# Raw-weight prefetch slots for the last layer, and re-pacing of the precomputed weight sums across layers 0 to 2

A Trainium2 kernel in Tile, reviewed for correctness before it was run.

## The reference

~~~python
import jax, jax.numpy as jnp
from jax import lax
import numpy as np
D_MODEL = 1024
BATCH = 1
SEQ = 256
DEPTH = 4
N_MIXERS = 3
EPS = 1e-6
CHUNK = 128
A_WIDTH = 2 * D_MODEL
A_GROUPS = 8
A_GROUP_DIM = A_WIDTH // A_GROUPS
HEAD_DIM = 128
B_HEADS = D_MODEL // HEAD_DIM
B_PATTERNS = ((128, 1), (512, 4), (2048, 16))
N_B_GROUPS = len(B_PATTERNS)
B_WIDTH = B_HEADS * HEAD_DIM
B_IN_WIDTH = 3 * N_B_GROUPS * B_WIDTH + B_WIDTH
ROPE_DIM = HEAD_DIM // 4
ROPE_THETA = 500000.0
POOL_SIZES = (2, 4, 8, 16)
N_POOL = len(POOL_SIZES)
C_WIDTH = 2 * D_MODEL
C_GROUP = C_WIDTH // N_POOL
N_A = (DEPTH + 2) // 3
N_B = (DEPTH + 1) // 3
N_C = DEPTH // 3
kernel_name = "hybrid_gmlp_dilated_attn_pool_interleaved"
def rms_norm(x, g):
    xf = x.astype(jnp.float32)
    y = xf * lax.rsqrt(jnp.mean(xf * xf, axis=-1, keepdims=True) + EPS)
    return (y * g.astype(jnp.float32)).astype(x.dtype)
def rotary_tables(seq_len):
    half = ROPE_DIM // 2
    inv_freq = jnp.power(jnp.float32(ROPE_THETA), -jnp.arange(half, dtype=jnp.float32) / half)
    ang = jnp.arange(seq_len, dtype=jnp.float32)[:, None] * inv_freq[None, :]
    return jnp.cos(ang)[None, :, None, :], jnp.sin(ang)[None, :, None, :]
def apply_partial_rotary(x, cos, sin):
    half = ROPE_DIM // 2
    x1 = x[..., :half].astype(jnp.float32)
    x2 = x[..., half:ROPE_DIM].astype(jnp.float32)
    rot = jnp.concatenate([x1 * cos - x2 * sin, x2 * cos + x1 * sin], axis=-1)
    return jnp.concatenate([rot.astype(x.dtype), x[..., ROPE_DIM:]], axis=-1)
def dilated_window_attention(q, k, v, span, dilation):
    bsz, S, H, hd = q.shape
    blk = span
    L = S // dilation
    nb = -(-L // blk)
    Lp = nb * blk
    def to_blocks(t):
        t = t.reshape(bsz, L, dilation, H, hd).transpose(0, 2, 1, 3, 4)
        t = jnp.pad(t, ((0, 0), (0, 0), (0, Lp - L), (0, 0), (0, 0)))
        return t.reshape(bsz, dilation, nb, blk, H, hd)
    def with_prev(t):
        prev = jnp.pad(t, ((0, 0), (0, 0), (1, 0), (0, 0), (0, 0), (0, 0)))[:, :, :-1]
        return jnp.concatenate([prev, t], axis=3)
    qb = to_blocks(q).astype(jnp.float32)
    kk = with_prev(to_blocks(k)).astype(jnp.float32)
    vv = with_prev(to_blocks(v)).astype(jnp.float32)
    scores = jnp.einsum('brnqhd,brnkhd->brnhqk', qb, kk) * (1.0 / np.sqrt(hd)).astype(np.float32)
    qi = jnp.arange(blk)[:, None]
    ki = jnp.arange(2 * blk)[None, :]
    dist = blk + qi - ki
    band = (dist >= 0) & (dist <= span)
    has_prev = (jnp.arange(nb) > 0)[:, None, None] | (ki >= blk)[None]
    mask = band[None] & has_prev
    scores = jnp.where(mask[None, None, :, None], scores, -jnp.inf)
    lse = jax.nn.logsumexp(scores, axis=-1)
    p = jnp.exp(scores - lse[..., None])
    o = jnp.einsum('brnhqk,brnkhd->brnqhd', p, vv)
    o = o.reshape(bsz, dilation, Lp, H, hd)[:, :, :L].transpose(0, 2, 1, 3, 4).reshape(bsz, S, H, hd)
    lse = lse.transpose(0, 1, 2, 4, 3).reshape(bsz, dilation, Lp, H)[:, :, :L]
    lse = lse.transpose(0, 2, 1, 3).reshape(bsz, S, H)
    return o, lse
def mixer_a(h, w_in, v_gain, w_s, b_s, w_out):
    bsz, S, _ = h.shape
    proj = h @ w_in
    u = proj[..., :A_WIDTH]
    v = rms_norm(proj[..., A_WIDTH:2 * A_WIDTH], v_gain)
    z = proj[..., 2 * A_WIDTH:]
    nc = S // CHUNK
    v = v.reshape(bsz, nc, CHUNK, A_GROUPS, A_GROUP_DIM)
    causal = jnp.tril(jnp.ones((CHUNK, CHUNK), dtype=bool))
    ws = jnp.where(causal[None], w_s, jnp.zeros_like(w_s))
    mixed = jnp.einsum('gij,bcjgd->bcigd', ws, v) + b_s.T[None, None, :, :, None]
    mixed = mixed.reshape(bsz, S, A_WIDTH)
    y = u * mixed * jax.nn.silu(z)
    return y @ w_out
def mixer_b(h, w_in, q_gain, k_gain, w_out):
    bsz, S, _ = h.shape
    proj = h @ w_in
    n_qkv = 3 * N_B_GROUPS * B_WIDTH
    qkv = proj[..., :n_qkv].reshape(bsz, S, 3, N_B_GROUPS, B_HEADS, HEAD_DIM)
    z = proj[..., n_qkv:]
    cos, sin = rotary_tables(S)
    outs, lses = [], []
    for g, (window, dilation) in enumerate(B_PATTERNS):
        q = apply_partial_rotary(rms_norm(qkv[:, :, 0, g], q_gain[g]), cos, sin)
        k = apply_partial_rotary(rms_norm(qkv[:, :, 1, g], k_gain[g]), cos, sin)
        o, lse = dilated_window_attention(q, k, qkv[:, :, 2, g], window // dilation, dilation)
        outs.append(o)
        lses.append(lse)
    wgt = jax.nn.softmax(jnp.stack(lses), axis=0)
    o = jnp.einsum('gbsh,gbshd->bshd', wgt, jnp.stack(outs))
    y = o.reshape(bsz, S, B_WIDTH).astype(h.dtype) * jax.nn.silu(z)
    return y @ w_out
def causal_mean(x, window):
    S = x.shape[1]
    c = jnp.cumsum(x.astype(jnp.float32), axis=1)
    c_prev = jnp.pad(c, ((0, 0), (window, 0), (0, 0)))[:, :S]
    cnt = jnp.minimum(jnp.arange(S) + 1, window).astype(jnp.float32)
    return ((c - c_prev) / cnt[None, :, None]).astype(x.dtype)
def mixer_c(h, w_in, w_grp, scale, w_out):
    bsz, S, _ = h.shape
    proj = h @ w_in
    xc = proj[..., :C_WIDTH].reshape(bsz, S, N_POOL, C_GROUP)
    z = proj[..., C_WIDTH:]
    pooled = jnp.stack([causal_mean(xc[:, :, g], w) for g, w in enumerate(POOL_SIZES)], axis=2)
    mixed = jnp.einsum('bsgc,gcd->bsgd', pooled - xc, w_grp).reshape(bsz, S, C_WIDTH) * scale
    y = mixed * jax.nn.silu(z)
    return y @ w_out
def setup_inputs(seed: int = 0) -> dict:
    key = jax.random.key(seed)
    ks = jax.random.split(key, 16)
    f32 = jnp.float32
    def nrm(k, shape, fan_in):
        return jax.random.normal(k, shape, f32) * (fan_in ** -0.5)
    def gain(k, shape):
        return 1.0 + 0.1 * jax.random.normal(k, shape, f32)
    return {
        "x": jax.random.normal(ks[0], (BATCH, SEQ, D_MODEL), f32),
        "norm_gain": gain(ks[1], (DEPTH, D_MODEL)),
        "a_w_in": nrm(ks[2], (N_A, D_MODEL, 3 * A_WIDTH), D_MODEL),
        "a_v_gain": gain(ks[3], (N_A, A_WIDTH)),
        "a_w_s": nrm(ks[4], (N_A, A_GROUPS, CHUNK, CHUNK), CHUNK),
        "a_b_s": gain(ks[5], (N_A, A_GROUPS, CHUNK)),
        "a_w_out": nrm(ks[6], (N_A, A_WIDTH, D_MODEL), A_WIDTH),
        "b_w_in": nrm(ks[7], (N_B, D_MODEL, B_IN_WIDTH), D_MODEL),
        "b_q_gain": gain(ks[8], (N_B, N_B_GROUPS, HEAD_DIM)),
        "b_k_gain": gain(ks[9], (N_B, N_B_GROUPS, HEAD_DIM)),
        "b_w_out": nrm(ks[10], (N_B, B_WIDTH, D_MODEL), B_WIDTH),
        "c_w_in": nrm(ks[11], (N_C, D_MODEL, 2 * C_WIDTH), D_MODEL),
        "c_w_grp": nrm(ks[12], (N_C, N_POOL, C_GROUP, C_GROUP), C_GROUP),
        "c_scale": gain(ks[13], (N_C, C_WIDTH)),
        "c_w_out": nrm(ks[14], (N_C, C_WIDTH, D_MODEL), C_WIDTH),
    }
def reference(x, norm_gain, a_w_in, a_v_gain, a_w_s, a_b_s, a_w_out,
              b_w_in, b_q_gain, b_k_gain, b_w_out,
              c_w_in, c_w_grp, c_scale, c_w_out):
    for i in range(DEPTH):
        kind, j = i % N_MIXERS, i // N_MIXERS
        h = rms_norm(x, norm_gain[i])
        if kind == 0:
            y = mixer_a(h, a_w_in[j], a_v_gain[j], a_w_s[j], a_b_s[j], a_w_out[j])
        elif kind == 1:
            y = mixer_b(h, b_w_in[j], b_q_gain[j], b_k_gain[j], b_w_out[j])
        else:
            y = mixer_c(h, c_w_in[j], c_w_grp[j], c_scale[j], c_w_out[j])
        x = x + y.astype(x.dtype)
    return x
_drawn_inputs = setup_inputs
def setup_inputs(seed=0):
    import zlib
    import numpy as np
    out = dict(_drawn_inputs(seed))
    spreads = {}
    factors = {'b_q_gain': 6.576, 'b_k_gain': 5.769}
    for name, (base, spread) in spreads.items():
        noise = np.random.default_rng([zlib.crc32(name.encode()), seed]).standard_normal(out[name].shape)
        drawn = base * np.exp(spread * noise) if base else spread * noise
        out[name] = __import__('jax').numpy.asarray(drawn.astype(out[name].dtype))
    for name, factor in factors.items():
        out[name] = (out[name] * factor).astype(out[name].dtype)
    return out
~~~

## The kernel before

This version passed the check below.

Parts that the change does not touch are left out, as marked.

~~~python
import math
import numpy as np
import concourse.bass as bass
import concourse.tile as tile
from concourse import mybir
from concourse._compat import with_exitstack
from concourse.masks import make_identity
F32 = mybir.dt.float32
F32R = mybir.dt.float32r
BF16 = mybir.dt.bfloat16
AF = mybir.ActivationFunctionType
ALU = mybir.AluOpType
PSUM = bass.MemoryType.PSUM
P = 128
D = 1024
S = 256
KT = D // P
HALF = 512
DEPTH = 4
EPS = 1e-6
HD = 128
NHEAD = 8
NG = 3
DILATIONS = (1, 4, 16)
SPAN = 128
ROPE = 32
POOLS = (2, 4, 8, 16)
C_ORDER = (3, 2, 1, 0)
PAD = 16
SCALE = 1.0 / math.sqrt(HD)
NEG = -1.0e30
UNIT = 1024
RAW_BUFS = 4
W_BUFS = 7
AHEAD = 5
TAIL = 4
MIX_LAG = 4
LAST_LAG = 1
LAST_AHEAD = 3
WARM = 13
SEVEN = (1, 3)
FIRST_PARTS = 5
@with_exitstack
def hybrid_trunk_kernel(ctx, tc, x, wts, norm_gainT, a_v_gain, a_wsT, a_bsT, b_gl, b_gv, c_scaleT,
                        masks, rope, rcnt, out):
    nc = tc.nc
    n_units = wts.shape[0]
    cp = ctx.enter_context(tc.tile_pool(name="cp", bufs=1))
    wp = ctx.enter_context(tc.tile_pool(name="wp", bufs=1))
    ps = ctx.enter_context(tc.tile_pool(name="ps", bufs=1, space=PSUM))
    dp = ctx.enter_context(tc.tile_pool(name="dp", bufs=1, space=bass.MemoryType.DRAM))
    def pp(name):
        return ps.tile([P, HALF], F32, tag="pp", name=name, bufs=4)
    def trp(name):
        return ps.tile([P, HALF], F32, tag="tr", name=name, bufs=1)
    def atp(name):
        return ps.tile([P, HALF], F32, tag="at", name=name, bufs=3)
    def tiny(n, name, tag="t"):
        return cp.tile([P, n], F32, tag=f"{tag}{n}", name=name, bufs=8)
    def pair(pool, shape, tag, name, bufs):
        return (pool.tile(shape, F32R, tag=tag + "h", name=name + "h", bufs=bufs),
                pool.tile(shape, F32R, tag=tag + "l", name=name + "l", bufs=bufs))
    def mm3(out_ap, lh, rh, start, stop):
        nc.tensor.matmul(out_ap, lh[0], rh[0], start=start, stop=False, skip_group_check=True)
# ... lines 65 to 71 left out
    now = [0]
    rms_due = [None]
    def spawn(gen, delay=0):
        if delay == 0:
# ... lines 76 to 80 left out
    def tick():
        now[0] += 1
        if rms_due[0] and rms_due[0][0] <= now[0]:
            rms_due[0][1]()
            rms_due[0] = None
        for e in list(tasks):
            if e[0] <= now[0]:
                try:
                    e[0] = now[0] + next(e[1])
                except StopIteration:
                    tasks.remove(e)
    done = set()
    def need(key):
        n = 0
        while key not in done:
            tick()
            n += 1
            assert n < 1000, (key, sorted(map(str, done)), [(e[1].__name__, e[1].gi_frame.f_lineno) for e in tasks])
    raws = []
    units = []
    used = [0]
    loaded = [0]
    split = [0]
    seq = list(range(n_units))
    sums = {(n, j): dp.tile([4, P, UNIT], F32, name=f"sums{n}{j}") for n in SEVEN for j in range(2)}
    def seven_units(n):
        return n_units - 48 + 8 * n
    for n in reversed(SEVEN):
        z = seven_units(n)
        seq[z:z + 8] = [e[j] for e in (((n, 0, 0), (n, 0, 1)), (z, z + 1), (z + 6, z + 7), ((n, 3, 0), (n, 3, 1)),
                                       (z + 2, z + 3), ((n, 2, 0), (n, 2, 1)), ((n, 1, 0), (n, 1, 1)))
                        for j in range(2)]
    n_seq = len(seq)
    def load_units(n):
        while loaded[0] < min(n, n_seq):
            i = loaded[0]
            raw = wp.tile([P, 2, HALF], F32, tag="wr", name=f"wr{i}", bufs=RAW_BUFS)
            src = sums[seq[i][0], seq[i][2]][seq[i][1]] if isinstance(seq[i], tuple) else wts[seq[i]]
            nc.sync.dma_start(raw, src.rearrange("p (k n) -> p k n", n=HALF))
            raws.append(raw)
            loaded[0] += 1
    def sums_of_quarters(parts):
        for n, j, c in parts:
            z = seven_units(n) + j
            cs = slice(c * 256, (c + 1) * 256)
            q = cp.tile([P, 4, 256], F32, tag="xs", name=f"qs{n}{j}{c}", bufs=1)
            nc.sync.dma_start(q, wts[z:z + 8:2][:, :, cs].rearrange("i p c -> p i c"))
            yield 6
            for a, b in ((0, 2), (2, 3), (3, 0), (1, 3)):
                nc.vector.tensor_tensor(q[:, a], q[:, a], q[:, b], op=ALU.add)
            yield 3
            nc.sync.dma_start(sums[n, j][:, :, cs].rearrange("i p c -> p i c"), q)
            yield 4
    lowered = [0]
    def split_hi(n):
        while split[0] < min(n, n_seq):
            u = split[0]
            load_units(u + 1)
            hi, lo = pair(wp, [P, 2, HALF], "w", f"w{u}", W_BUFS)
            hi_of(hi, raws[u])
            units.append((hi, lo))
            split[0] += 1
    def split_units(n):
        split_hi(n)
        while lowered[0] < min(n, n_seq):
            u = lowered[0]
            lo_of(units[u][1], raws[u], units[u][0])
            lowered[0] += 1
            load_units(u + 1 + RAW_BUFS)
    def next_unit():
        u = used[0]
        used[0] += 1
        split_units(u + 1)
        return units[u]
    def step(i, ahead=AHEAD, due=True):
        if due:
            tick()
        if i % 2 == 0:
            split_hi(used[0] + ahead)
        else:
            split_units(used[0] + ahead)
    xx = cp.tile([P, 2, D], F32, tag="x", name="x")
    xt = [xx[:, t] for t in range(2)]
    ident = cp.tile([P, P], F32, tag="ident", name="ident")
    m05_row = cp.tile([P, 32], F32, tag="m05", name="m05")
    junk = cp.tile([P, HALF + 32], BF16, tag="junk", name="junk")[:, :HALF]
    hT = cp.tile([P, 2 * KT * S + 16], F32R, tag="hT", name="hT")
    gT = cp.tile([P, DEPTH, KT], F32, tag="gT", name="gT")
    kc_first = cp.tile([P, 3 * D], F32, tag="kc", name="kc0")
    def load_x(k0, k1):
        nc.sync.dma_start(xx[:, :, k0 * P:k1 * P], x.rearrange("(t p) c -> p t c", p=P)[:, :, k0 * P:k1 * P])
    raws.append(wp.tile([P, 2, HALF], F32, tag="wr", name="wr0", bufs=RAW_BUFS))
    loaded[0] += 1
    first_unit = wts[0].rearrange("p (k n) -> p k n", n=HALF)
    nc.scalar.dma_start(raws[0][:, 0], first_unit[:, 0])
    nc.scalar.dma_start(gT, norm_gainT)
    load_x(0, 2)
    nc.sync.dma_start(raws[0][:, 1], first_unit[:, 1])
    load_x(2, 4)
    load_units(2)
    load_x(4, 8)
    load_units(RAW_BUFS)
    nc.sync.dma_start(kc_first[:, :HALF], a_v_gain[0:1, :HALF].partition_broadcast(P))
    make_identity(nc, ident)
    m05 = m05_row[:, :4]
    nc.gpsimd.memset(m05_row[:, :8], -0.5)
    r_rows = [m05_row[:, 8 * t + 8:8 * t + 9] for t in range(2)]
    def late(layer):
        return layer == 0
    r_tok = [None, None]
    def h_parts(layer):
        o = 16 if layer in (0, DEPTH - 1) else 0
        return [hT[:, o + i * KT * S:o + (i + 1) * KT * S].rearrange("p (k s) -> p k s", s=S) for i in range(2)]
    hcur = [None, None]
    warm = atp("warm")
    for _ in range(WARM):
# ... lines 197 to 201 left out
    def norm_rms(layer, t, ss):
        ms = tiny(1, f"ms{layer}{t}")
        nc.vector.scalar_tensor_tensor(ms, ss[:, 0:1], EPS, ss[:, 1:2], op0=ALU.add, op1=ALU.add)
        r = r_rows[t] if late(layer) else tiny(1, f"r{layer}{t}")
        r_tok[t] = r
        nc.gpsimd.tensor_tensor(r, ms, m05[:, 0:1], op=ALU.pow)
        return r
    def norm_scale(layer, t, r):
        if late(layer):
            return xt[t].rearrange("p (n c) -> p n c", c=HALF)
        xs = cp.tile([P, 2, HALF], F32, tag="xs", name=f"xs{layer}{t}", bufs=1)
        for n in range(2):
            nc.vector.tensor_scalar(xs[:, n], xt[t][:, n * HALF:(n + 1) * HALF], r[:, 0:1], None, op0=ALU.mult)
        return xs
    def h_turn(layer, t, n, xs, bank):
        pt = bank(f"hp{layer}{t}{n}").rearrange("p (k c) -> p k c", c=P)
        for k in range(4):
            nc.tensor.transpose(pt[:, k], xs[:, n, k * P:(k + 1) * P], ident)
        return pt
    def h_high(layer, t, k, pt):
        nc.scalar.activation(h_parts(layer)[0][:, k, t * P:(t + 1) * P], pt[:, k % 4], AF.Copy,
                             scale=gT[:, layer, k:k + 1])
    def h_low(layer, t, k, pt):
        hTh, hTl = (a[:, k, t * P:(t + 1) * P] for a in h_parts(layer))
        nc.vector.scalar_tensor_tensor(hTl, pt[:, k % 4], gT[:, layer, k:k + 1], hTh.bitcast(F32), op0=ALU.mult,
                                       op1=ALU.subtract)
    def norm_transpose(layer, t, xs):
        pts = [h_turn(layer, t, n, xs, trp if n else atp) for n in range(2)]
        for k in range(KT):
            h_high(layer, t, k, pts[k // 4])
# ... lines 232 to 235 left out
    def norm_task(layer, t, ss):
        r = norm_rms(layer, t, ss[t])
        yield 1
        xs = norm_scale(layer, t, r)
        yield 3 - t
        for i in norm_transpose(layer, t, xs):
            if t == 0 and i == KT + 1:
                yield 1
            if t == 0 and i == KT + 3:
                spawn(norm_task(layer, 1, ss))
        done.add(("h", layer, t))
# ... lines 247 to 249 left out
    def h_all(k):
        return hcur[0][:, k, :], hcur[1][:, k, :]
    def proj_tok(name, skew=None):
        o = [pp(f"{name}_{t}") for t in range(2)]
        if skew is not None:
            ws = [next_unit() for j in range(4)]
            for t in range(2):
# ... lines 257 to 273 left out
    def proj_first(name):
# ... lines 275 to 277 left out
        def turn(u):
            pts[u] = (trp if u == 3 else atp)(f"hp0{u}").rearrange("p (k t c) -> p k t c", t=2, c=P)
            for t in range(2):
                for k in range(2):
                    nc.tensor.transpose(pts[u][:, k, t], xt[t][:, (2 * u + k) * P:(2 * u + k + 1) * P], ident)
        def part(k):
            return pts[k // 2][:, k % 2].rearrange("p t c -> p (t c)"), gT[:, 0, k:k + 1]
        def high(k):
            pt, g = part(k)
            nc.scalar.activation(hh[:, k], pt, AF.Copy, scale=g)
        def low(k):
            pt, g = part(k)
            nc.vector.scalar_tensor_tensor(hl[:, k], pt, g, hh[:, k].bitcast(F32), op0=ALU.mult, op1=ALU.subtract)
        def w_pair(u):
            units.append(pair(wp, [P, 2, HALF], "w", f"w{u}", W_BUFS))
            split[0] += 1
        def w_high(u, kk):
            hi_of(units[u][0][:, kk], raws[u][:, kk])
        def w_low(u, kk):
            lo_of(units[u][1][:, kk], raws[u][:, kk], units[u][0][:, kk])
            if kk:
                lowered[0] += 1
                load_units(u + 1 + RAW_BUFS)
        def products(k):
            wh, wl = (a[:, k % 2] for a in units[k // 2])
            for t in range(2):
                for i, h in enumerate(h_t(k, t)):
                    nc.tensor.matmul(o[t], h, wh, start=k == 0 and i == 0, stop=False, skip_group_check=True)
            for t in range(2):
                nc.tensor.matmul(o[t], h_t(k, t)[0], wl, start=False, stop=k == KT - 1, skip_group_check=True)
        turn(0)
        turn(1)
        w_pair(0)
        high(0)
        high(1)
        low(0)
        low(1)
        for kk in range(2):
            w_high(0, kk)
            w_low(0, kk)
        products(0)
        products(1)
        turn(2)
        high(2)
        high(3)
# ... lines 323 to 359 left out
    def proj_feat(name):
        o = [pp(f"{name}_{i}") for i in range(2)]
        for j in range(4):
            w = next_unit()
            for kk in range(2):
                k = 2 * j + kk
                for c in range(4):
                    sl = slice(c * P, (c + 1) * P)
                    mm3(o[c // 2][:, (c % 2) * S:(c % 2 + 1) * S], (w[0][:, kk, sl], w[1][:, kk, sl]),
                        h_all(k), k == 0 and c % 2 == 0, k == KT - 1)
                step(kk)
        return o
    def proj_out(layer, nkt, yT):
        acc = [[pp(f"wo{layer}_{t}{n}") for n in range(2)] for t in range(2)]
        jt = (nkt - TAIL) // 2
        for j in range(jt):
            for n in range(2):
                w = next_unit()
                for kk in range(2):
                    k = 2 * j + kk
                    for t in range(2):
                        mm3(acc[t][n], yT(k, t), (w[0][:, kk], w[1][:, kk]), k == 0, False)
                    step(kk, AHEAD if nkt == 16 else LAST_AHEAD)
        tail = [(j, n, next_unit()) for j in range(jt, nkt // 2) for n in range(2)]
        if nkt == 16:
            tail.sort(key=lambda e: e[1])
        ss = [tiny(2, f"ss{layer}_{t}") for t in range(2)]
        for t in range(2):
            for i, (j, n, w) in enumerate(tail):
                for kk in range(2):
                    k = 2 * j + kk
                    mm3(acc[t][n], yT(k, t), (w[0][:, kk], w[1][:, kk]), False, k == nkt - 1)
                if t == 0 and nkt == 16 and i == 0:
                    split_units(used[0] + 3)
                if t == 0 and nkt != 16 and i == 2:
                    split_units(used[0] + 1)
                    split_hi(used[0] + 3)
                if t == 1 and i == 0:
                    split_units(used[0] + 4)
                if j == nkt // 2 - 1:
# ... lines 400 to 403 left out
                    elif t == 0:
                        half_ss(t, n, ss[t])
                if layer < DEPTH - 1 and i == 3:
                    if t == 0:
                        split_units(used[0] + 2)
                        spawn(norm_task(layer + 1, 0, ss))
                        split_units(used[0] + 3)
                    else:
                        for n in range(2):
                            half_ss(1, n, ss[1])
                tick()
    def load_a(layer, j):
        kc = kc_first if layer == 0 else cp.tile([P, 3 * D], F32, tag="kc", name=f"kc{layer}")
        wsT = kc[:, 2 * D:].rearrange("p (g c) -> p g c", c=P)
        n0 = HALF if layer == 0 else 0
        nc.gpsimd.dma_start(kc[:, n0:2 * D], a_v_gain[j:j + 1, n0:].partition_broadcast(P))
        nc.gpsimd.dma_start(wsT, a_wsT[j])
        bsT = cp.tile([P, 24], F32, tag="bs", name=f"bs{layer}")[:, :8]
        nc.gpsimd.dma_start(bsT, a_bsT[:, j])
        for g in range(8):
            nc.gpsimd.affine_select(out=wsT[:, g], in_=wsT[:, g], pattern=[[1, P]], compare_op=ALU.is_ge,
                                    fill=0.0, base=0, channel_multiplier=-1)
        return kc, wsT, bsT
    def layer_a(layer, consts, pl, mid):
        hcur[:] = h_parts(layer)
        first = proj_first(f"v{layer}0") if layer == 0 else None
        kc, wsT, bsT = consts()
        def tmp(tag, name, bufs):
            return pl.tile([P, HALF], F32, tag=tag, name=name, bufs=bufs)
        vs = [tiny(8, f"vs{layer}{t}")[:, :4] for t in range(2)]
        v = []
        wsr = []
        def v_task(n, o):
            vh, vl = pair(pl, [P, 2, HALF], "v", f"v{layer}{n}", 5)
            v.append((vh, vl))
            vv = [tmp("vv", f"vv{layer}{n}{t}", 2) for t in range(2)]
            for t in range(2):
                nc.scalar.activation(junk, o[t], AF.Square, scale=r_tok[t][:, 0:1] if late(layer) else 1.0,
                                     accum_out=vs[t][:, n:n + 1])
                nc.vector.tensor_tensor(vv[t], o[t], kc[:, n * HALF:(n + 1) * HALF], op=ALU.mult)
            yield 1
            for t in range(2):
                hi_of(vh[:, t], vv[t])
            yield 1
            for t in range(2):
                lo_of(vl[:, t], vv[t], vh[:, t])
            done.add(("v", layer, n))
            if n < 3:
# ... lines 452 to 469 left out
                nc.scalar.activation(wh, wsT, AF.Copy, scale=rs[t][:, 0:1])
                yield 1
                nc.vector.scalar_tensor_tensor(wl, wsT, rs[t][:, 0:1], wh.bitcast(F32), op0=ALU.mult,
                                               op1=ALU.subtract)
                wsr.append((wh, wl))
            done.add(("wsr", layer))
            mid()
        yT = []
        mxs = {}
        def mix_task(n):
            while ("wsr", layer) not in done or ("v", layer, n) not in done:
                yield 1
            mxs[n] = []
            for t in range(2):
                mx = atp(f"mx{layer}{n}{t}")
                for gg in range(2):
                    g = 2 * n + gg
                    sl = slice(gg * 256, (gg + 1) * 256)
                    mm3(mx[:, sl], (wsr[t][0][:, g], wsr[t][1][:, g]),
                        (v[n][0][:, t, sl], v[n][1][:, t, sl]), True, True)
                mxs[n].append(mx)
            done.add(("mx", layer, n))
        def y_task(n, up, us):
            while ("mx", layer, n) not in done:
                yield 1
            yh, yl = pair(pl, [P, 4, S], "v", f"y{layer}{n}", 5)
            yT.append((yh, yl))
            ys = []
            for t in range(2):
                y = tmp("yy", f"yy{layer}{n}{t}", 2)
                if late(layer):
                    nc.vector.scalar_tensor_tensor(us[t], up[t], r_tok[t][:, 0:1], us[t], op0=ALU.mult, op1=ALU.mult)
                else:
                    nc.vector.tensor_tensor(us[t], up[t], us[t], op=ALU.mult)
                for gg in range(2):
                    sl = slice(gg * 256, (gg + 1) * 256)
                    nc.vector.scalar_tensor_tensor(y[:, sl], mxs[n][t][:, sl], bsT[:, 2 * n + gg:2 * n + gg + 1],
                                                   us[t][:, sl], op0=ALU.add, op1=ALU.mult)
                ys.append(y)
            yield 2
            for t in range(2):
                sl = slice(t * P, (t + 1) * P)
                pt = trp(f"yp{layer}{n}{t}").rearrange("p (k c) -> p k c", c=P)
                for k in range(4):
                    nc.tensor.transpose(pt[:, k], ys[t][:, k * P:(k + 1) * P], ident)
                hi_of(yh[:, :, sl], pt)
                yield 1
                lo_of(yl[:, :, sl], pt, yh[:, :, sl])
                if t == 0:
                    yield 1
            done.add(("y", layer, n))
        if layer == DEPTH - 1:
            smh, sml = pair(pl, [P, 4, 4, P], "sm", f"sm{layer}", 1)
        def sums_task():
            q = {}
            for k, t in ((1, 1), (0, 1), (0, 0), (1, 0)):
                d = q[k, t] = tmp("sz", f"sq{layer}{k}{t}", 4).rearrange("p (k c) -> p k c", c=P)
                hh, hl = (a[:, 4 * k:4 * k + 4, t * P:(t + 1) * P].bitcast(F32) for a in hcur)
                nc.vector.tensor_tensor(d, hh, hl, op=ALU.add)
                yield 1
            a11, a12, a21, a22 = q[0, 0], q[1, 0], q[0, 1], q[1, 1]
            for i, (d, a, b, op) in enumerate(((a22, a21, a22, ALU.subtract), (a21, a11, a21, ALU.subtract),
# ... lines 532 to 539 left out
        def seven_products(n):
# ... lines 541 to 543 left out
            def product(o, a, first):
                for j in range(2):
                    w = next_unit()
                    for kk in range(2):
                        k = 2 * j + kk
                        mm3(o, a(k), (w[0][:, kk], w[1][:, kk]), first and k == 0, k == 3)
                        step(kk, due=kk == 1)
            def minus(o, name):
# ... lines 552 to 570 left out
            spawn(keep_task("n2", minus, xb), 1)
            yb = pp(f"yb{layer}{n}")
            product(yb, lambda k: h_t(4 + k, 0), True)
            z0, u0 = r["p1"], r["n2"]
            def first_task():
                nc.vector.tensor_tensor(z0, yb, z0, op=ALU.add)
                nc.scalar.activation(z0, z0, AF.Silu)
                yield 1
                nc.vector.tensor_tensor(u0, zb, u0, op=ALU.add)
            spawn(first_task(), 1)
            spawn(mix_task(n), 2)
            product(xb, sm(S_A11_A21), False)
            spawn(keep_task("n3", minus, xb), 1)
            wb = pp(f"wb{layer}{n}")
            product(wb, lambda k: h_t(4 + k, 1), True)
            z1, u1 = r["n3"], r["q5"]
            def second_task():
                nc.vector.tensor_tensor(u1, u1, z1, op=ALU.add)
                nc.vector.tensor_tensor(z1, wb, z1, op=ALU.subtract)
                nc.scalar.activation(z1, z1, AF.Silu)
                yield 1
            spawn(second_task(), 1)
            spawn(y_task(n, (u0, u1), (z0, z1)), 2)
        for n in range(4):
            spawn(v_task(n, first if first and n == 0 else
                         proj_tok(f"v{layer}{n}", skew=layer if n == 0 else None)))
            if layer == DEPTH - 1 and n == 0:
                spawn(sums_task(), 4)
        if layer == 0:
            spawn(sums_of_quarters(parts[:FIRST_PARTS]))
        for n in range(4):
            if layer == DEPTH - 1 and n in SEVEN:
                seven_products(n)
                continue
            zp = proj_tok(f"z{layer}{n}")
            us = []
            for t in range(2):
                sz = tmp("sz", f"sz{layer}{n}{t}", 4)
                nc.scalar.activation(sz, zp[t], AF.Silu, scale=r_tok[t][:, 0:1] if late(layer) else 1.0)
                us.append(sz)
            spawn(mix_task(n), 4)
            spawn(y_task(n, proj_tok(f"u{layer}{n}"), us))
        def get(k, t):
            need(("y", layer, k // 4))
            sl = slice(t * P, (t + 1) * P)
            return yT[k // 4][0][:, k % 4, sl], yT[k // 4][1][:, k % 4, sl]
        proj_out(layer, 16, get)
    def load_b():
        kc = cp.tile([P, 3 * D], F32, tag="kc", name="kcb")
        n = NG * 2 * ROPE
        gl = kc[:, :2 * n]
        nc.gpsimd.dma_start(gl, b_gl.partition_broadcast(P))
# ... lines 623 to 626 left out
        gv = cp.tile([P, 2 * NG], F32, tag="gv", name="gv")
# ... lines 628 to 637 left out
    def layer_b(layer, consts, pl):
# ... lines 639 to 644 left out
        def qk_task(hp, g, o):
# ... lines 646 to 649 left out
            qn = [pl.tile([P, 4, HD], F32, tag="qn", name=f"qn{hp}{g}{t}", bufs=2) for t in range(2)]
# ... lines 651 to 661 left out
            def rotate(t):
                ra = pl.tile([P, 4, ROPE], F32, tag="ra", name=f"ra{hp}{g}{t}", bufs=1)
                rb = pl.tile([P, 4, ROPE], F32, tag="rb", name=f"rb{hp}{g}{t}", bufs=1)
# ... lines 665 to 672 left out
                nc.vector.tensor_tensor(qn[t][:, :, :ROPE], ra, rb, op=ALU.add)
            pts = [None, None]
            def transpose(t):
                pts[t] = trp(f"qt{hp}{g}{t}").rearrange("p (h c) -> p h c", c=P)
# ... lines 677 to 681 left out
            def low(t):
                for a in range(2):
                    d = (slice(None), slice(2 * a, 2 * a + 2), slice(t * P, (t + 1) * P))
                    nc.vector.scalar_tensor_tensor(ql[d], pts[t][:, 2 * a:2 * a + 2], gv[:, 2 * g + a:2 * g + a + 1],
                                                   qh[d].bitcast(F32), op0=ALU.mult, op1=ALU.subtract)
# ... lines 687 to 689 left out
            yield 3
            assert rms_due[0] is None
            scale(0)
            yield 1
# ... lines 694 to 708 left out
        def score_task(hp, h):
            p0 = pl.tile([P, NG, P], F32, tag="p0", name=f"p0{hp}{h}", bufs=2)
            p1 = pl.tile([P, NG, S], F32, tag="p1", name=f"p1{hp}{h}", bufs=2)
# ... lines 712 to 729 left out
            nc.vector.tensor_tensor_reduce(f0, s0[:, :NG * P], m0, 1.0, -3.0e38, op0=ALU.add, op1=ALU.max,
                                           accum_out=mx[0])
            nc.vector.tensor_scalar(nb[0], mx[0], -SCALE, None, op0=ALU.mult)
            nc.scalar.activation(f0, f0, AF.Exp, bias=nb[0][:, 0:1], scale=SCALE, accum_out=l[0])
            yield 1
            nc.vector.tensor_tensor_reduce(f1[:, :2 * S], s1[0], m1[:, :2 * S], 1.0, -3.0e38,
                                           op0=ALU.add, op1=ALU.max, accum_out=mx[1])
            nc.vector.tensor_tensor_reduce(f1[:, 2 * S:], s1[1][:, :S], m1[:, 2 * S:], 1.0, mx[1][:, 0:1],
                                           op0=ALU.add, op1=ALU.max, accum_out=mx[2])
            nc.vector.tensor_scalar(nb[1], mx[2], -SCALE, None, op0=ALU.mult)
            nc.scalar.activation(f1, f1, AF.Exp, bias=nb[1][:, 0:1], scale=SCALE, accum_out=l[1])
            yield 2
# ... lines 742 to 748 left out
        def mix_task(hp, vals, szT):
# ... lines 750 to 776 left out
            def product(ci):
                pt, th, tl, c, off = pts[ci]
                for (h, g, kt), c0 in zip(chunks[ci], off):
                    w = S if kt == 0 else P
                    mm3(o[:, (h + 1) * S - w:(h + 1) * S], val(g, kt, h), (th[:, c0:c0 + w], tl[:, c0:c0 + w]),
                        g == 0 and kt == 0, (h, g, kt) in ends)
            yh, yl = pair(pl, [P, 2, S], "yb", f"yb{hp}", 4)
            yT.append((yh, yl))
            def gated(h):
# ... lines 786 to 789 left out
                lo_of(yl[:, h], szT[:, sl], yh[:, h])
            nch = len(chunks)
            for i in range(nch + 2):
                if i >= 2:
                    while ("v", hp) not in done or ("v2", hp) not in done:
                        yield 1
                    product(i - 2)
                if i < nch:
                    while any(("p", hp, h) not in done for h, _, _ in chunks[i]):
                        yield 1
                    transpose(i)
# ... lines 801 to 807 left out
        def val_task(hp, o, vh, vl):
            for t in range(2):
                hi_of(vh[:, t], o[t])
            yield 1
            for t in range(2):
                lo_of(vl[:, t], o[t], vh[:, t])
            done.add(("v", hp))
        def val2_task(hp, vp, v2h, v2l):
            fl = "p t c -> p (t c)"
            hi_of(v2h.rearrange(fl), vp)
            yield 1
            lo_of(v2l.rearrange(fl), vp, v2h.rearrange(fl))
            done.add(("v2", hp))
        def gate(b):
            zp = proj_feat(f"bz{b}")
            for i in range(2):
                nc.scalar.activation(szT[:, 2 * b + i], zp[i], AF.Silu)
        szT = pl.tile([P, 4, HALF], F32, name="szT")
        for hp in range(NHEAD // 2):
            for g in range(NG):
                spawn(qk_task(hp, g, proj_tok(f"qk{hp}{g}", skew=layer if hp == 0 and g == 0 else None)))
                if hp == 0 and g == 0:
                    spawn(sums_of_quarters(parts[FIRST_PARTS:]))
                    gate(0)
                    gate(1)
            o = proj_tok(f"v01{hp}")
            vh, vl = pair(pl, [P, 2, HALF], "v01", f"v01{hp}", 1)
            spawn(val_task(hp, o, vh, vl))
            vp = pp(f"v2p{hp}")
            for j in range(2):
                w = [a.rearrange("p a b -> p (a b)") for a in next_unit()]
                for kk in range(4):
                    k = 4 * j + kk
                    ws = [a[:, kk * 256:(kk + 1) * 256] for a in w]
                    for t in range(2):
                        mm3(vp[:, t * 256:(t + 1) * 256], h_t(k, t), ws, k == 0 and t == 0, k == KT - 1)
                    if kk % 2:
                        step(kk // 2)
            v2h, v2l = pair(pl, [P, 2, 256], "v2", f"v2{hp}", 1)
            spawn(val2_task(hp, vp, v2h, v2l))
            spawn(mix_task(hp, (vh, vl, v2h, v2l), szT[:, hp]), LAST_LAG if hp == NHEAD // 2 - 1 else MIX_LAG)
        def get(k, t):
            need(("yb", k // 2))
            sl = slice(t * P, (t + 1) * P)
            return yT[k // 2][0][:, k % 2, sl], yT[k // 2][1][:, k % 2, sl]
        proj_out(layer, 8, get)
    def layer_c(layer, pl):
        hcur[:] = h_parts(layer)
        csc = pl.tile([P, 32], F32, name="csc")[:, :16]
        nc.gpsimd.dma_start(csc, c_scaleT)
        rcn = pl.tile([P, 4, PAD], F32, name="rcn")
        nc.gpsimd.dma_start(rcn, rcnt)
        def tmp(tag, name, bufs):
            return pl.tile([P, HALF], F32, tag=tag, name=name, bufs=bufs)
        def padded(tag, name, bufs):
            return pl.tile([P, 2, PAD + S], F32, tag=tag, name=name, bufs=bufs)
# ... lines 864 to 887 left out
        def pool_task(g, xp):
# ... lines 889 to 896 left out
            for i in range(2):
                cur, lag = xc[i], 1
                while lag < w:
                    nx = padded("nx", f"nx{g}{i}{lag}", 3)
                    lo = 2 * lag - 1
# ... lines 902 to 905 left out
                d = pl.tile([P, 2, S], F32, tag="cdd", name=f"cdd{g}{i}", bufs=2)
                nc.vector.scalar_tensor_tensor(d, cur[:, :, PAD:], 1.0 / w, xc[i][:, :, PAD:], op0=ALU.mult,
                                               op1=ALU.subtract)
                e = pl.tile([P, 2, PAD], F32, tag="ce", name=f"ce{g}{i}", bufs=2)[:, :, :w - 1]
# ... lines 910 to 916 left out
        def group(g):
# ... lines 918 to 920 left out
            for j in range(2):
                w = next_unit()
                for kk in range(2):
                    k = 2 * j + kk
                    for c in range(4):
                        sl = slice(c * P, (c + 1) * P)
                        mm3(o[c // 2][:, (c % 2) * S:(c % 2 + 1) * S], (w[0][:, kk, sl], w[1][:, kk, sl]),
                            (dh[:, k], dl[:, k]), k == 0 and c % 2 == 0, k == 3)
                    step(kk)
            need(("sz", g))
            spawn(group_task(g, o))
        def group_task(g, o):
            yh, yl = pair(pl, [P, 4, S], "cy", f"cy{g}", 4)
            yT[g] = (yh, yl)
            ys = []
            for i in range(2):
                y = pl.tile([P, 2, S], F32, tag="cyy", name=f"cyy{g}{i}", bufs=2)
                for a in range(2):
                    c = 4 * g + 2 * i + a
                    nc.vector.scalar_tensor_tensor(y[:, a], o[i][:, a * S:(a + 1) * S], csc[:, c:c + 1],
                                                   szs[g][i][:, a * S:(a + 1) * S], op0=ALU.mult, op1=ALU.mult)
                ys.append(y)
            yield 1
            for i in range(2):
                hi_of(yh[:, 2 * i:2 * i + 2], ys[i])
            yield 1
            for i in range(2):
                lo_of(yl[:, 2 * i:2 * i + 2], ys[i], yh[:, 2 * i:2 * i + 2])
            done.add(("cy", g))
        a, b, c, d = C_ORDER
        spawn(gate_tok(a, proj_tok(f"cz{a}", skew=layer)))
        spawn(gate_feat(b, proj_feat(f"cz{b}")))
        spawn(pool_task(a, proj_feat(f"cx{a}")))
        spawn(pool_task(b, proj_feat(f"cx{b}")))
        spawn(pool_task(c, proj_feat(f"cx{c}")))
        group(a)
        spawn(gate_feat(c, proj_feat(f"cz{c}")))
        group(b)
        spawn(pool_task(d, proj_feat(f"cx{d}")))
        group(c)
        spawn(gate_feat(d, proj_feat(f"cz{d}")))
        group(d)
        def get(k, t):
            need(("cy", C_ORDER[k // 4]))
            yh, yl = yT[C_ORDER[k // 4]]
            sl = slice(t * P, (t + 1) * P)
            return yh[:, k % 4, sl], yl[:, k % 4, sl]
        proj_out(layer, 16, get)
    box = {}
    parts = [(n, j, c) for n in SEVEN for j in range(2) for c in range(4)]
    def after_ws():
        spawn(load_b())
    with tc.tile_pool(name="L0", bufs=1, reuse_waits="tile") as pl:
        layer_a(0, lambda: load_a(0, 0), pl, after_ws)
    with tc.tile_pool(name="L1", bufs=1, reuse_waits="tile") as pl:
        layer_b(1, box["b"], pl)
    with tc.tile_pool(name="L2", bufs=1, reuse_waits="tile") as pl:
        consts = load_a(3, 1)
        layer_c(2, pl)
    with tc.tile_pool(name="L3", bufs=1, reuse_waits="tile") as pl:
        layer_a(3, lambda: consts, pl, lambda: None)
    last = {}
    keep = mybir.DependencyInfo(mybir.DependencyClass.NoSync, mybir.DependencyReason.DATA)
    for i in list(nc.cur_bb.bb.instructions):
# ... lines 985 to 987 left out
        if e in last:
            tc.add_manual_dep(i, last[e].name, keep, reason="program order")
# ... lines 990 to 997 left out
def _weight_stream(a_w_in, a_w_out, b_w_in, b_w_out, c_w_in, c_w_grp, c_w_out):
    parts = []
    def layer_a(j):
        w = a_w_in[j]
        for n in range(4):
            parts.append(_units(w[:, 2048 + n * HALF:2048 + (n + 1) * HALF]))
        for n in range(4):
            parts.append(_units(w[:, 4096 + n * HALF:4096 + (n + 1) * HALF]))
            parts.append(_units(w[:, n * HALF:(n + 1) * HALF]))
        parts.append(_out_units(a_w_out[j]))
    layer_a(0)
    w = b_w_in[0]
    for hp in range(4):
# ... lines 1011 to 1013 left out
        for g in range(3):
            parts.append(_units(np.concatenate([cols(0, g), cols(1, g)], axis=1)))
            if hp == 0 and g == 0:
                parts.append(_units(w[:, 9216:9728]))
                parts.append(_units(w[:, 9728:10240]))
        parts.append(_units(np.concatenate([cols(2, 0), cols(2, 1)], axis=1)))
        parts.append(cols(2, 2).reshape(2, 4, P, 256).transpose(0, 2, 1, 3).reshape(2, P, UNIT))
    parts.append(_out_units(b_w_out[0]))
    w = c_w_in[0]
    def xc(g):
        parts.append(_units(w[:, g * HALF:(g + 1) * HALF]))
    def zc(g):
        parts.append(_units(w[:, 2048 + g * HALF:2048 + (g + 1) * HALF]))
    def gr(g):
        parts.append(_units(c_w_grp[0, g]))
    a, b, c, d = C_ORDER
    for f, g in ((zc, a), (zc, b), (xc, a), (xc, b), (xc, c), (gr, a), (zc, c), (gr, b), (xc, d), (gr, c),
                 (zc, d), (gr, d)):
        f(g)
    parts.append(_out_units(np.concatenate([c_w_out[0, g * HALF:(g + 1) * HALF] for g in C_ORDER], axis=0)))
    layer_a(1)
    return np.concatenate(parts, axis=0)
def _masks():
    q = np.arange(S)[:, None]
    k = np.arange(S)[None, :]
    ms = []
    for dil in DILATIONS:
# ... lines 1041 to 1045 left out
def _rope():
    inv = np.power(500000.0, -np.arange(16) / 16.0).astype(np.float32)
    ang = (np.arange(S, dtype=np.float32)[:, None] * inv[None, :]).astype(np.float64)
    c, s = np.cos(ang).astype(np.float32), np.sin(ang).astype(np.float32)
    tab = np.stack([np.concatenate([c, c], 1), np.concatenate([-s, s], 1)])
    return np.ascontiguousarray(tab.reshape(2, 2, P, ROPE).transpose(2, 0, 1, 3))
def _rcnt():
    r = np.stack([1.0 / np.minimum(np.arange(PAD) + 1, w) for w in POOLS]).astype(np.float32)
    return np.ascontiguousarray(np.broadcast_to(r[None], (P, 4, PAD)))
_OUTS = [((S, D), 'float32')]
def kernel(**inputs):
# ... lines 1057 to 1080 left out
    for name, a in host.items():
        a = np.ascontiguousarray(a)
        arrays[f"in_{name}_dram"] = a
        args.append(nc.dram_tensor(f"in_{name}_dram", a.shape, mybir.dt.from_np(a.dtype), kind="ExternalInput").ap())
    for n, (shape, dtype) in enumerate(_OUTS):
        dt = mybir.dt.from_np(np.dtype(dtype))
        args.append(nc.dram_tensor(f"out_{n}_dram", shape, dt, kind="ExternalOutput").ap())
# ... lines 1088 to 1092 left out
~~~

## The change

The last layer streams many weight units, so the change gives their raw loads two extra 4 KiB landing places: the `xs` slot, idle by then, and a new `wx` slot in the last layer's pool. `raw_users` and `load_free` issue each load once the previous user of its slot has been lowered. The sums of weight quarters are spread over layers 0, 1 and 2 as 4, 8 and 4 parts, with one vector add per tick and longer gaps, so that they disturb the main stream less. The final transposes after the seven-product blocks are also given more slack.

~~~diff
--- before.py
+++ after.py
@@ -38,9 +38,9 @@
 LAST_LAG = 1
 LAST_AHEAD = 3
 WARM = 13
 SEVEN = (1, 3)
-FIRST_PARTS = 5
+PARTS = (4, 8)
 @with_exitstack
 def hybrid_trunk_kernel(ctx, tc, x, wts, norm_gainT, a_v_gain, a_wsT, a_bsT, b_gl, b_gv, c_scaleT,
                         masks, rope, rcnt, out):
     nc = tc.nc
@@ -100,8 +100,9 @@
     units = []
     used = [0]
     loaded = [0]
     split = [0]
+    lowered = [0]
     seq = list(range(n_units))
     sums = {(n, j): dp.tile([4, P, UNIT], F32, name=f"sums{n}{j}") for n in SEVEN for j in range(2)}
     def seven_units(n):
         return n_units - 48 + 8 * n
@@ -110,12 +111,22 @@
         seq[z:z + 8] = [e[j] for e in (((n, 0, 0), (n, 0, 1)), (z, z + 1), (z + 6, z + 7), ((n, 3, 0), (n, 3, 1)),
                                        (z + 2, z + 3), ((n, 2, 0), (n, 2, 1)), ((n, 1, 0), (n, 1, 1)))
                         for j in range(2)]
     n_seq = len(seq)
+    raw_users = {"wr": [-1] * RAW_BUFS, "xs": [-1], "wx": [-1]}
+    last_pool = [None]
+    def raw_place(i):
+        return ("wr", "wr", "wr", "wr", "xs", "wx")[i % 6] if i >= n_units - 48 else "wr"
+    def load_free():
+        while loaded[0] < n_seq and raw_users[raw_place(loaded[0])][0] < lowered[0]:
+            load_units(loaded[0] + 1)
     def load_units(n):
         while loaded[0] < min(n, n_seq):
             i = loaded[0]
-            raw = wp.tile([P, 2, HALF], F32, tag="wr", name=f"wr{i}", bufs=RAW_BUFS)
+            tag = raw_place(i)
+            pool = {"wr": wp, "xs": cp, "wx": last_pool[0]}[tag]
+            raw = pool.tile([P, 2, HALF], F32, tag=tag, name=f"wr{i}", bufs=len(raw_users[tag]))
+            raw_users[tag] = raw_users[tag][1:] + [i]
             src = sums[seq[i][0], seq[i][2]][seq[i][1]] if isinstance(seq[i], tuple) else wts[seq[i]]
             nc.sync.dma_start(raw, src.rearrange("p (k n) -> p k n", n=HALF))
             raws.append(raw)
             loaded[0] += 1
@@ -124,15 +135,15 @@
             z = seven_units(n) + j
             cs = slice(c * 256, (c + 1) * 256)
             q = cp.tile([P, 4, 256], F32, tag="xs", name=f"qs{n}{j}{c}", bufs=1)
             nc.sync.dma_start(q, wts[z:z + 8:2][:, :, cs].rearrange("i p c -> p i c"))
-            yield 6
+            yield 8
             for a, b in ((0, 2), (2, 3), (3, 0), (1, 3)):
                 nc.vector.tensor_tensor(q[:, a], q[:, a], q[:, b], op=ALU.add)
-            yield 3
+                yield 1
+            yield 2
             nc.sync.dma_start(sums[n, j][:, :, cs].rearrange("i p c -> p i c"), q)
-            yield 4
-    lowered = [0]
+            yield 6
     def split_hi(n):
         while split[0] < min(n, n_seq):
             u = split[0]
             load_units(u + 1)
@@ -145,9 +156,9 @@
         while lowered[0] < min(n, n_seq):
             u = lowered[0]
             lo_of(units[u][1], raws[u], units[u][0])
             lowered[0] += 1
-            load_units(u + 1 + RAW_BUFS)
+            load_free()
     def next_unit():
         u = used[0]
         used[0] += 1
         split_units(u + 1)
@@ -169,8 +180,9 @@
     kc_first = cp.tile([P, 3 * D], F32, tag="kc", name="kc0")
     def load_x(k0, k1):
         nc.sync.dma_start(xx[:, :, k0 * P:k1 * P], x.rearrange("(t p) c -> p t c", p=P)[:, :, k0 * P:k1 * P])
     raws.append(wp.tile([P, 2, HALF], F32, tag="wr", name="wr0", bufs=RAW_BUFS))
+    raw_users["wr"] = raw_users["wr"][1:] + [0]
     loaded[0] += 1
     first_unit = wts[0].rearrange("p (k n) -> p k n", n=HALF)
     nc.scalar.dma_start(raws[0][:, 0], first_unit[:, 0])
     nc.scalar.dma_start(gT, norm_gainT)
@@ -296,9 +308,9 @@
         def w_low(u, kk):
             lo_of(units[u][1][:, kk], raws[u][:, kk], units[u][0][:, kk])
             if kk:
                 lowered[0] += 1
-                load_units(u + 1 + RAW_BUFS)
+                load_free()
         def products(k):
             wh, wl = (a[:, k % 2] for a in units[k // 2])
             for t in range(2):
                 for i, h in enumerate(h_t(k, t)):
@@ -425,8 +437,9 @@
                                     fill=0.0, base=0, channel_multiplier=-1)
         return kc, wsT, bsT
     def layer_a(layer, consts, pl, mid):
         hcur[:] = h_parts(layer)
+        last_pool[0] = pl
         first = proj_first(f"v{layer}0") if layer == 0 else None
         kc, wsT, bsT = consts()
         def tmp(tag, name, bufs):
             return pl.tile([P, HALF], F32, tag=tag, name=name, bufs=bufs)
@@ -488,9 +501,9 @@
                     mm3(mx[:, sl], (wsr[t][0][:, g], wsr[t][1][:, g]),
                         (v[n][0][:, t, sl], v[n][1][:, t, sl]), True, True)
                 mxs[n].append(mx)
             done.add(("mx", layer, n))
-        def y_task(n, up, us):
+        def y_task(n, up, us, wait=2):
             while ("mx", layer, n) not in done:
                 yield 1
             yh, yl = pair(pl, [P, 4, S], "v", f"y{layer}{n}", 5)
             yT.append((yh, yl))
@@ -505,9 +518,9 @@
                     sl = slice(gg * 256, (gg + 1) * 256)
                     nc.vector.scalar_tensor_tensor(y[:, sl], mxs[n][t][:, sl], bsT[:, 2 * n + gg:2 * n + gg + 1],
                                                    us[t][:, sl], op0=ALU.add, op1=ALU.mult)
                 ys.append(y)
-            yield 2
+            yield wait
             for t in range(2):
                 sl = slice(t * P, (t + 1) * P)
                 pt = trp(f"yp{layer}{n}{t}").rearrange("p (k c) -> p k c", c=P)
                 for k in range(4):
@@ -589,16 +602,16 @@
                 nc.vector.tensor_tensor(z1, wb, z1, op=ALU.subtract)
                 nc.scalar.activation(z1, z1, AF.Silu)
                 yield 1
             spawn(second_task(), 1)
-            spawn(y_task(n, (u0, u1), (z0, z1)), 2)
+            spawn(y_task(n, (u0, u1), (z0, z1), 5), 2)
         for n in range(4):
             spawn(v_task(n, first if first and n == 0 else
                          proj_tok(f"v{layer}{n}", skew=layer if n == 0 else None)))
             if layer == DEPTH - 1 and n == 0:
                 spawn(sums_task(), 4)
         if layer == 0:
-            spawn(sums_of_quarters(parts[:FIRST_PARTS]))
+            spawn(sums_of_quarters(parts[:PARTS[0]]))
         for n in range(4):
             if layer == DEPTH - 1 and n in SEVEN:
                 seven_products(n)
                 continue
@@ -826,9 +839,9 @@
         for hp in range(NHEAD // 2):
             for g in range(NG):
                 spawn(qk_task(hp, g, proj_tok(f"qk{hp}{g}", skew=layer if hp == 0 and g == 0 else None)))
                 if hp == 0 and g == 0:
-                    spawn(sums_of_quarters(parts[FIRST_PARTS:]))
+                    spawn(sums_of_quarters(parts[PARTS[0]:sum(PARTS)]))
                     gate(0)
                     gate(1)
             o = proj_tok(f"v01{hp}")
             vh, vl = pair(pl, [P, 2, HALF], "v01", f"v01{hp}", 1)
@@ -952,8 +965,9 @@
         spawn(gate_feat(b, proj_feat(f"cz{b}")))
         spawn(pool_task(a, proj_feat(f"cx{a}")))
         spawn(pool_task(b, proj_feat(f"cx{b}")))
         spawn(pool_task(c, proj_feat(f"cx{c}")))
+        spawn(sums_of_quarters(parts[sum(PARTS):]))
         group(a)
         spawn(gate_feat(c, proj_feat(f"cz{c}")))
         group(b)
         spawn(pool_task(d, proj_feat(f"cx{d}")))
~~~

## The check

The check is the build for the chip, then a run in the instruction-level simulator with its race detector on. The run must end, and the outputs must be finite and agree with the reference within bounds. The ways it can end:

A. it passes
B. a data race: two accesses to the same memory (SBUF, PSUM or DRAM) that nothing orders, a PSUM bank conflict among them
C. a semaphore race: a wait that different increments can meet, or an increment or clear that is not ordered with a wait and can change what the wait sees
D. deadlock or hang: instructions wait on each other for ever, whether the build finds the cycle, the simulator stops, or the run times out
E. NaN or inf turns up in an output or on the way
F. wrong values: finite, but they differ from the reference by more than the check allows
G. a read of memory that was never written or still holds another tile's data, or an access out of bounds
H. the build refuses the kernel: no space, an operand or instruction that the hardware rules do not allow, or a check of the builder such as low-precision accumulation
I. the chip stops the program with an error

## The review, before the run

**Raw slots.** In the `wr`-only region `load_free` matches the old rule. Unit i loads when i−4 has been lowered, the same bound as `load_units(u + 1 + RAW_BUFS)`. The hand-made unit 0 is entered in `raw_users`.

By the shapes, `n_units` is 64+88+56+64 = 272, so the six-way rotation starts at unit 224. Unit 226 goes to `xs` and 227 to `wx`. Layer 3 starts at unit 208 and runs about ten units ahead, so `last_pool[0]` is already L3's pool when `wx` is first needed. Norm 3's `xs` tiles are finished by then, because the skewed `v30` projection needs both `h` halves. Safe.

**Sums data.** The four adds keep their order and operands. Tile tracks the DRAM tiles. The last four parts belong to n=3, j=1, which is read late in layer 3. Values are safe.

**Space.** `wx` adds 4 KiB per partition in L3. A rough count of the visible tiles plus a guess for the hidden ones stays just under 208 KiB. It is close but plausible.

**`y_task` wait of 5.** The `yy` tiles live longer, but the next `y_task` that uses them is about 16 ticks away, or absent. Safe.

**The `xs` tag, bufs=1.** This place deserves the least trust. The quarter tiles `q` and the tile of `norm_scale` for layers 1 to 3 share one slot. The end of the kernel pins instructions with `reason="program order"`. If `norm_scale` is traced while a `q` still has vector adds to come, its `tensor_scalar` waits for `q`'s release. The remaining adds sit behind that `tensor_scalar` on the vector engine. That is a cycle.

A part now loads at 0, adds at 8, 9, 10 and 11, stores at 14, and the next part starts at 20. Ticks from each spawn to the next layer's `norm_scale`:

- Layer 0: eight projections give 64, `proj_out` 24, the tail 3, then `yield 1`, so tick 92. The last store of 4 parts is at 60+14 = 74. Safe.
- Layer 1: 152 ticks of projections, 8 in `proj_out`, 3 in the tail, plus 1, so tick 164 before any extra ticks from `need()`. The last store of 8 parts is at 140+14 = 154. Safe by at least 10.
- Layer 2: the spawn comes only after `cx{c}`.
  - What remains is four groups of 4 ticks and three `proj_feat` of 8, which makes 40.
  - `proj_out` adds 24 and the tail 3. `norm_task(3, 0)` is therefore spawned at 67 and `norm_scale` runs at 68.
  - The fourth part loads at 60, adds at 68, 69, 70 and 71, and stores at 74.

In layer 2 the fourth `q` therefore still holds the only `xs` slot when the norm tile is first written. At tick 68 the older sums task issues its first add, then `norm_scale` writes `xs`. The other three adds come later in vector order.

Only extra ticks from `need()` could save it. About three would put the adds ahead of the norm write, and six would also put the store ahead. The pool tasks have 12 to 24 ticks before their groups, and the gate of the last group has 4. The `cy` results are also ready by the time `proj_out` asks. Few or no extra ticks seem likely. Some task bodies and the filter of the ordering loop are hidden, so a pass remains possible.

The old split left layer 2 without sums, and its 5 and 11 parts of 13 ticks ended at 61 and 139. The earlier version therefore never met this overlap.

**PSUM and semaphores.** No bank use changes beyond the later transposes, and Tile issues every wait. A race is unlikely.

Chances: A 32%, B 1%, C 1%, D 57%, E 1%, F 1%, G 2%, H 4%, I 1%.

Forecast: D

## The result

The version deadlocked.

~~~text
DeadlockException: Deadlock detected!
Tile wr215_6879 (needed by I-6880, InstDMACopy from kernel.py::130) is waiting for a slot of tag 'wr' of pool 'wp' (bufs=4); all of that tag's slots are held by wr211_6799, wr212_6817, wr213_6834, wr214_6837.
Tile xs30_6866 (needed by I-6867, InstTensorScalarPtr from kernel.py::226) is waiting for a slot of tag 'xs' of pool 'cp' (bufs=1); all of that tag's slots are held by qs313_6778.
If the tiles on a line above must be live at the same time, raise bufs= for their tag or give some of them another tag.
  line 1102, in kernel: with _tile.TileContext(nc) as tc:
~~~

## The repair

A later version passed the same check. Against the failing version:

~~~diff
--- before.py
+++ after.py
@@ -130,25 +130,25 @@
             nc.sync.dma_start(raw, src.rearrange("p (k n) -> p k n", n=HALF))
             raws.append(raw)
             loaded[0] += 1
     def sums_of_quarters(parts):
         for n, j, c in parts:
             z = seven_units(n) + j
             cs = slice(c * 256, (c + 1) * 256)
             q = cp.tile([P, 4, 256], F32, tag="xs", name=f"qs{n}{j}{c}", bufs=1)
             nc.sync.dma_start(q, wts[z:z + 8:2][:, :, cs].rearrange("i p c -> p i c"))
-            yield 8
+            yield 7
             for a, b in ((0, 2), (2, 3), (3, 0), (1, 3)):
                 nc.vector.tensor_tensor(q[:, a], q[:, a], q[:, b], op=ALU.add)
                 yield 1
             yield 2
             nc.sync.dma_start(sums[n, j][:, :, cs].rearrange("i p c -> p i c"), q)
-            yield 6
+            yield 4
     def split_hi(n):
         while split[0] < min(n, n_seq):
             u = split[0]
             load_units(u + 1)
             hi, lo = pair(wp, [P, 2, HALF], "w", f"w{u}", W_BUFS)
             hi_of(hi, raws[u])
             units.append((hi, lo))
             split[0] += 1
     def split_units(n):
@@ -956,23 +956,23 @@
             yield 1
             for i in range(2):
                 hi_of(yh[:, 2 * i:2 * i + 2], ys[i])
             yield 1
             for i in range(2):
                 lo_of(yl[:, 2 * i:2 * i + 2], ys[i], yh[:, 2 * i:2 * i + 2])
             done.add(("cy", g))
         a, b, c, d = C_ORDER
         spawn(gate_tok(a, proj_tok(f"cz{a}", skew=layer)))
+        spawn(sums_of_quarters(parts[sum(PARTS):]))
         spawn(gate_feat(b, proj_feat(f"cz{b}")))
         spawn(pool_task(a, proj_feat(f"cx{a}")))
         spawn(pool_task(b, proj_feat(f"cx{b}")))
         spawn(pool_task(c, proj_feat(f"cx{c}")))
-        spawn(sums_of_quarters(parts[sum(PARTS):]))
         group(a)
         spawn(gate_feat(c, proj_feat(f"cz{c}")))
         group(b)
         spawn(pool_task(d, proj_feat(f"cx{d}")))
         group(c)
         spawn(gate_feat(d, proj_feat(f"cz{d}")))
         group(d)
         def get(k, t):
             need(("cy", C_ORDER[k // 4]))
~~~

## Which parts matter

Each of these was run through the same check:

- only the part of the repair at lines 139 to 139 (from `yield 8`) of the failing version: deadlocked, as before
- only the part of the repair at lines 145 to 145 (from `yield 6`) of the failing version: passed the check
- only the part of the repair at lines 965 to 965 (from `spawn(gate_feat(b, proj_feat(f"cz{b}")))`) of the failing version: deadlocked ("DeadlockException: Deadlock detected! / Tile qs310_5870 (needed by I-5871, InstDMACopy from kernel.py::138) is waiting for a slot of tag 'xs' of pool 'cp' (bufs=1); all of that tag's slots are held by qs311_5614. / Tile cx0_0_6174 (needed by I-6176, InstMatmult from kernel.py::64) is waiting for a slot of tag 'pp' of pool 'ps' (bufs=4); all of that tag's slots are held by cg20_6102, cg21_6103, cz1_0_5957, cz1_1_5958.")
- only the part of the repair at lines 969 to 969 (from `spawn(sums_of_quarters(parts[sum(PARTS):]))`) of the failing version: produced NaN or inf ("NonfiniteError: sums31_69 has 131072 nan elements, 100%")

## Why

The fault lies in when the last sums task starts, `spawn(sums_of_quarters(parts[sum(PARTS):]))` after `cx{c}`, together with the slower pace, `yield 8`, one `yield 1` per add, `yield 2` and `yield 6`. One part loads its tile at tick 0, adds at 8, 9, 10 and 11, and stores at 14. The next part starts at 20.

`qs313` is n=3, j=1, c=3, the fourth of the last four parts. Counted from the spawn, it loads at tick 60, adds at 68 to 71 and stores at 74. The review counts `norm_scale` of layer 3 at tick 68, if `need()` adds nothing.

In code order `qs313_6778` is written first. The write of `xs30_6866` by I-6867, the `tensor_scalar` of `norm_scale`, comes later. The last adds and the store of `qs313` come after that. The tag `xs` has one slot, so the later tile `xs30` waits for the earlier tile `qs313` to be released. That release needs adds which stand behind I-6867 on the vector engine, whose instructions the end of the kernel appears to pin with `reason="program order"`. This is a cycle.

The `wr` line follows from it. In code order `wr211` to `wr214` come first and `wr215` is the waiter. `load_free` traces the load of `wr215` only once unit 211 is lowered, so the work that frees `wr211` was already issued. It most likely sits behind I-6867, though the body of `lo_of` is left out. The store of `qs313` is also on `nc.sync`, apparently behind the blocked load of `wr215`, which would close a second cycle.

The part runs fit this arithmetic:

- Line 145 alone (`yield 6` to `yield 4`) passed. The period is 18, so the fourth part adds at 62 to 65 and stores at 68. By the count this is the very tick of `norm_scale`, where the older task should run first. This line alone removes the deadlock, with no margin in the count.
- Line 139 alone (`yield 8` to `yield 7`) deadlocked as before. The fourth part adds at 64 to 67 and stores at 70. By the count all adds precede `norm_scale` and only the store follows, so a late store appears to be enough.
- Line 965 alone adds the early spawn and keeps the late one, so two tasks walk the same four parts.
  - The second starts 32 ticks after the first.
  - The first task's second tile, `qs311`, has then made its adds (28 to 31) but not its store (34).
  - `qs311` comes first in code order, and the second task's `qs310` waits for it. The store comes later on `nc.sync`, behind that waiting load.
- Line 969 alone deletes the only spawn, so `sums31` is never written and reads as NaN.

The two spawn lines are therefore one move and neither run tests it. The move without the yield changes was not run. By arithmetic it would put the last store at 74 against `norm_scale` at about 100. The whole repair has a period of 17 and a last store at 64, also against about 100.

This cures the fault: the last store now precedes the norm tile in code order, and the single slot is kept. The raw slots, `load_free` and the `wait` of `y_task` did not have to change, for the passing version keeps them.

Not settled: the exact tick of `norm_scale`, and which instructions the filter of the ordering loop pins, since those lines are left out.

## On a chip

This program never reached a chip, since the build refused it. If the same order were emitted with the same waits, it would hang: the vector engine would wait on a release that needs its own later instructions, and the Trainium skill's page "Debugging Trainium Hangs" lists an unsatisfiable set of semaphore waits as a cause of kernel hangs. That is an inference; no run above shows it.

## The review in hindsight

The review was right in letter, slot and place. The step that decided it was counting one part of the sums task in ticks for each layer and setting its last store against the next `norm_scale`: "In layer 2 the fourth `q` therefore still holds the only `xs` slot when the norm tile is first written." The tool names that pair, `qs313` and `xs30`.

There is one real flaw. The review closed the cycle through the vector adds only, and said of extra ticks that "About three would put the adds ahead of the norm write", as if that might save it. The run of line 139 alone does the equivalent: by the same count it puts all four adds ahead and leaves the store behind, and it still deadlocked. The code suggests the reason. The store is `nc.sync.dma_start(sums[n, j]...)`, on the same queue as the raw loads, and a raw load traced before it most likely waits on lowering work issued after `norm_scale`.

The review also did not follow the `wr` ring into the stall, which the tool's first line reports. The doubt about ticks from `need()` was fair, as several task bodies are left out.

## What to carry to other kernels

When tasks paced by ticks share a tag with one slot, work out for each task when its last access is traced, stores included, and compare that with the first write of the next user of the slot. With instructions kept in program order, any access of the old tile issued behind the new tile's first write can close a cycle, through the compute engine or through the DMA queue that both use. Changing one yield inside a loop shifts the last access by that amount for every time that yield is passed before it, so redo the sum for every place that spawns the task.
